# A change to a kernel

A Trainium2 kernel in raw Bass. Each change is traced through the code before it is run; then its result is given, and at the end why.

## The inputs

From the reference program:

~~~python
D_MODEL = 1024
BATCH = 1
SEQ = 256
DEPTH = 1
GRID_W = 64
CTX_LEN = 256
RET_HEADS = 4
RET_QK_DIM = 256
RET_V_DIM = 512
RET_QK_W = RET_HEADS * RET_QK_DIM
RET_V_W = RET_HEADS * RET_V_DIM
RET_CHUNK = 128
CONV_W = D_MODEL
CONV_K = 3
N_BRANCH = 2
N_GROUPS = 4
EXPERTS_PER_GROUP = 8
N_EXPERTS = N_GROUPS * EXPERTS_PER_GROUP
EXPERT_HIDDEN = 512
TOP_K_IN_GROUP = 2
ROPE_BASE = 10000.0
NORM_EPS = 1e-6
GN_EPS = 1e-5
OFF_Q = 0
OFF_K = OFF_Q + RET_QK_W
OFF_V = OFF_K + RET_QK_W
OFF_G = OFF_V + RET_V_W
OFF_CB = OFF_G + RET_V_W
OFF_CC = OFF_CB + CONV_W
OFF_CH = OFF_CC + CONV_W
OFF_GATE = OFF_CH + CONV_W
PROJ_W = OFF_GATE + N_BRANCH * D_MODEL
kernel_name = "hybrid_retention_shortconv_hmoe_dit"
_drawn_inputs = setup_inputs
def setup_inputs(seed: int = 0) -> dict:
    key = jax.random.key(seed)
    ks = jax.random.split(key, 24)
    nrm = jax.random.normal
    f32 = jnp.float32
    base_decay = -(5.0 + jnp.arange(RET_HEADS, dtype=f32)) * np.float32(np.log(2.0))
    return {
        'x': nrm(ks[0], (BATCH, SEQ, D_MODEL), f32),
        'c': nrm(ks[1], (BATCH, D_MODEL), f32),
        'ctx': nrm(ks[2], (BATCH, CTX_LEN, D_MODEL), f32),
        'c_ctx': nrm(ks[3], (D_MODEL,), f32),
        'w_mod': nrm(ks[4], (DEPTH, D_MODEL, 6 * D_MODEL), f32) * (0.5 * D_MODEL ** -0.5),
        'b_mod': nrm(ks[5], (DEPTH, 6 * D_MODEL), f32) * 0.02,
        'norm1_w': 1.0 + 0.02 * nrm(ks[6], (DEPTH, D_MODEL), f32),
        'norm2_w': 1.0 + 0.02 * nrm(ks[7], (DEPTH, D_MODEL), f32),
        'w_in': nrm(ks[8], (DEPTH, D_MODEL, PROJ_W), f32) * D_MODEL ** -0.5,
        'ret_log_decay': base_decay[None, None, :] + 0.1 * nrm(ks[9], (DEPTH, 2, RET_HEADS), f32),
        'ret_gn_w': 1.0 + 0.02 * nrm(ks[10], (DEPTH, RET_V_W), f32),
        'w_ret_o': nrm(ks[11], (DEPTH, RET_V_W, D_MODEL), f32) * RET_V_W ** -0.5,
        'conv_w': nrm(ks[12], (DEPTH, CONV_K, CONV_W), f32) * CONV_K ** -0.5,
        'w_conv_o': nrm(ks[13], (DEPTH, CONV_W, D_MODEL), f32) * CONV_W ** -0.5,
        'w_out': nrm(ks[14], (DEPTH, D_MODEL, D_MODEL), f32) * D_MODEL ** -0.5,
        'router_group_w': nrm(ks[15], (DEPTH, D_MODEL, N_GROUPS), f32) * D_MODEL ** -0.5,
        'router_group_b': 0.01 * nrm(ks[16], (DEPTH, N_GROUPS), f32),
        'router_expert_w': nrm(ks[17], (DEPTH, D_MODEL, N_EXPERTS), f32) * D_MODEL ** -0.5,
        'router_expert_b': 0.01 * nrm(ks[18], (DEPTH, N_EXPERTS), f32),
        'expert_w13': nrm(ks[19], (DEPTH, N_EXPERTS, D_MODEL, 2 * EXPERT_HIDDEN), f32) * D_MODEL ** -0.5,
        'expert_w2': nrm(ks[20], (DEPTH, N_EXPERTS, EXPERT_HIDDEN, D_MODEL), f32) * EXPERT_HIDDEN ** -0.5,
        'final_norm_w': 1.0 + 0.02 * nrm(ks[21], (D_MODEL,), f32),
    }
def setup_inputs(seed=0):
    import zlib
    import numpy as np
    out = dict(_drawn_inputs(seed))
    spreads = {}
    factors = {'norm1_w': 5.032,
     'norm2_w': 18.278,
     'ret_gn_w': 64.0,
     'router_group_b': 64.0,
     'router_expert_b': 64.0,
     'final_norm_w': 7.457}
    for name, (base, spread) in spreads.items():
        noise = np.random.default_rng([zlib.crc32(name.encode()), seed]).standard_normal(out[name].shape)
        drawn = base * np.exp(spread * noise) if base else spread * noise
        out[name] = jnp.asarray(drawn.astype(out[name].dtype))
    for name, factor in factors.items():
        out[name] = (out[name] * factor).astype(out[name].dtype)
    return out
~~~

## The kernel

This version passes the check below. Parts that the changes do not touch are left out, as marked.

~~~python
from contextlib import ExitStack
import numpy as np
import concourse.bass as bass
from concourse import mybir
F32 = mybir.dt.float32
F32R = mybir.dt.float32r
I32 = mybir.dt.int32
ACT = mybir.ActivationFunctionType
ALU = mybir.AluOpType
AX = mybir.AxisListType
P = 128
D = 1024
T = 256
GRID = 64
H = 4
QK = 256
DV = 512
KT = D // P
NE = 32
NG = 4
EPG = 8
HID = 512
CAP = 64
NORM_EPS = 1e-6
GN_EPS = 1e-5
BIG = 3.0e38
W_Q, W_K, W_V, W_G, W_CB, W_CC, W_CH, W_GATE = 0, 2, 4, 8, 12, 14, 16, 18
RAW = 3
HL = 2
HLB = 3
STEPS = ([("TV", 0), ("XT", 0), ("XT", 1), ("XT", 2)]
         + [(k, j) for j in range(4) for k in ("M", "MC")]
         + [("K", 0), ("Q", 0), ("V", 0), ("S", 0), ("G", 0), ("PV", 0), ("V", 1), ("M", 4), ("T", 0), ("RO", 0),
            ("M", 5), ("S", 1), ("G", 1), ("PV", 1), ("K", 1), ("M", 6), ("T", 1), ("RO", 1),
            ("M", 7), ("Q", 1), ("V", 2), ("S", 2), ("G", 2), ("PV", 2), ("V", 3), ("M", 8), ("T", 2), ("RO", 2),
            ("M", 9), ("S", 3), ("G", 3), ("PV", 3), ("CH", 0), ("M", 10), ("T", 3), ("RO", 3),
            ("CC", 0), ("CB", 0), ("CH", 1), ("CC", 1), ("CO", 0), ("CB", 1), ("GA", 0), ("CO", 1),
            ("GA", 1), ("GB", 0), ("M", 11), ("GB", 1), ("MB", 4), ("MB", 5), ("WO", 0), ("WO", 1),
            ("MA", 6), ("MA", 7), ("MB", 8), ("MB", 9), ("HT", 0), ("MA", 10), ("MA", 11), ("LG", 0), ("PS", 0)])
M_BANK = {4: 4, 5: 0, 6: 4, 7: 0, 8: 4, 9: 0, 10: 4}
CHUNKED = ("M", "K", "Q", "V", "G", "RO", "CH", "CC", "CB", "CO", "GA", "GB", "WO")
CHUNKS = [s for s in STEPS if s[0] in CHUNKED]
C0 = len(CHUNKS)
assert C0 % RAW == 0
ACT_KINDS = ("TV", "XT", "M", "K", "V", "S", "G", "PV", "T", "CH", "CB", "GA", "GB", "MA", "HT", "LG")
DVE_KINDS = ("TV", "XT", "MC", "MB", "K", "Q", "V", "S", "PV", "T", "RO", "CC", "CB", "CO", "GA", "GB",
             "WO", "HT", "LG", "PS")
def pe_count(step):
    return STEPS.index(step) + 1
def act_count(step):
    return sum(s[0] in ACT_KINDS for s in STEPS[:STEPS.index(step) + 1])
def dve_count(step):
    return sum(s[0] in DVE_KINDS for s in STEPS[:STEPS.index(step) + 1])
def block_kernel(nc, x, c, ctx_in, c_ctx, w_mod, b_mod, norm1_w, norm2_w, w_in, ret_log_decay, ret_gn_w,
# ... lines 55 to 57 left out
    with stack:
        def sem(name):
            return stack.enter_context(nc.semaphore(name))
        BASE = -(-nc.sbuf_base // 64) * 64
        def at(name, kib, shape, dt=F32):
            return nc.alloc_sbuf_tensor_at(name, shape, dt, offset=BASE + int(kib * 1024))
# ... lines 64 to 66 left out
        hxh = at("hxh", 112, [P, KT, T], F32R)
        hxl = at("hxl", 120, [P, KT, T], F32R)
        hch = at("hch", 128, [P, KT, T], F32R)
        hcl = at("hcl", 136, [P, KT, T], F32R)
# ... lines 71 to 83 left out
        yth = at("yth", 180, [P, 4, T], F32R)
        ytl = at("ytl", 184, [P, 4, T], F32R)
# ... lines 86 to 114 left out
        def small(name, shape, dt=F32):
            n = 1
            for s in shape[1:]:
                n *= s
            t = at(name, small_at[0], shape, dt)
            small_at[0] += -(-n * 4 // 32) * 32 / 1024
            return t
# ... lines 122 to 149 left out
        mask = at("mask", 175.5, [P, 2, NE])
        ps = stack.enter_context(nc.psum_tensor("ps", [P, 8, 512], F32))
        landed = [sem(f"landed{i}") for i in range(RAW)]
        hi_done, lo_done, chunk_done = sem("hi_done"), sem("lo_done"), sem("chunk_done")
        pe_step, act_step, dve_step = sem("pe_step"), sem("act_step"), sem("dve_step")
        act_chain, dve_chain = sem("act_chain"), sem("dve_chain")
        in_landed = {n: sem(f"in_{n}") for n in ("consts", "vecs", "x", "ctx", "decay", "xres", "norm2", "router", "finw")}
# ... lines 157 to 173 left out
        fin_ready = sem("fin_ready")
        def k_rows(w, rows=8):
            return w.rearrange("(k p) n -> p k n", p=P)
        w_in_v = k_rows(w_in[0])
# ... lines 178 to 182 left out
        w2_v = expert_w2[0].rearrange("e (k p) n -> e p k n", p=P)
        def wide(t):
            return t[:, :, :].rearrange("p (k a) n -> p k (a n)", a=2)
        def col512(v, j):
            return v[:, :, 512 * j:512 * (j + 1)]
        def chunk_source(kind, j):
            at_col = {"K": W_K, "Q": W_Q, "V": W_V, "G": W_G, "CB": W_CB, "CC": W_CC, "CH": W_CH,
                      "GA": W_GATE, "GB": W_GATE + 2}
            if kind == "M":
                return False, col512(w_mod_v, j)
            if kind == "WO":
                return False, col512(w_out_v, j)
            if kind == "RO":
                return True, w_ro_v[j]
            if kind == "CO":
                return True, w_co_v[j]
            return False, col512(w_in_v, at_col[kind] + j)
        class Chain:
            def __init__(self, eng, s):
                self.eng, self.s, self.n = eng, s, 0
            def link(self, ins):
                self.n += 1
                ins.then_inc(self.s, 1)
                self.eng.wait_ge(self.s, self.n)
        def split_hi(eng, raw_slot, lands, part_slot):
            eng.wait_ge(landed[raw_slot], lands)
            for half in range(2):
                k = slice(4 * half, 4 * half + 4)
                eng.activation(hi[part_slot][:, k, :], raw[raw_slot][:, k, :], ACT.Copy).then_inc(hi_done, 1)
        def split_lo(eng, j, raw_slot, part_slot):
            for half in range(2):
                k = slice(4 * half, 4 * half + 4)
                eng.wait_ge(hi_done, 2 * j + half + 1)
                eng.tensor_tensor(lo[part_slot][:, k, :], raw[raw_slot][:, k, :], hi[part_slot][:, k, :],
                                  ALU.subtract).then_inc(lo_done, 1)
        def mixer_slot_free(eng, j):
            if j >= HL:
                eng.wait_ge(pe_step, pe_count(CHUNKS[j - HL]))
        def mixer_hi(eng, j):
            mixer_slot_free(eng, j)
            split_hi(eng, j % RAW, 16 * (j // RAW + 1), j % HL)
        def mixer_lo(eng, j):
            mixer_slot_free(eng, j)
            split_lo(eng, j, j % RAW, j % HL)
        def first_half(i, s):
            return (i, 0) if isinstance(i, int) and i == 0 and s == 0 else (i, 3 * s - 1)
        def second_weights(i, s):
            return (i, 3 * s + 1)
        def number(r, place):
            return C0 + 3 * NE * r + 6 * place[0] + place[1]
        def lands_of(r, place):
            return 16 * (C0 // RAW + NE * r + 2 * place[0] + place[1] // RAW + 1)
        def expert_slot_free(eng, r, place):
            m = number(r, place) - C0
            if isinstance(m, int) and m < HLB:
                eng.wait_ge(pe_step, pe_count(CHUNKS[C0 - 2 + min(m, 1)]))
            else:
                eng.wait_ge(chunk_done, m - HLB + 1)
        def expert_hi(eng, r, place):
            expert_slot_free(eng, r, place)
            split_hi(eng, place[1] % RAW, lands_of(r, place), place[1] % HLB)
        def expert_lo(eng, r, place):
            expert_slot_free(eng, r, place)
            split_lo(eng, number(r, place), place[1] % RAW, place[1] % HLB)
        def nxt(place):
            return place[0], place[1] + 1
        block = stack.enter_context(nc.Block())
        @block.sync
        def _(sp):
            sp.dma_start(vrow[0:8, :], c[0].rearrange("(k p) -> k p", p=P)).then_inc(in_landed["vecs"], 16)
            sp.dma_start(vrow[8:16, :], c_ctx.rearrange("(k p) -> k p", p=P)).then_inc(in_landed["vecs"], 16)
            sp.dma_start(vrow[16:24, :], norm1_w[0].rearrange("(k p) -> k p", p=P)).then_inc(in_landed["vecs"], 16)
            sp.dma_start(vrow[24:40, :], ret_gn_w[0].rearrange("(k p) -> k p", p=P)).then_inc(in_landed["vecs"], 16)
            sp.dma_start(vrow[40:64, :], conv_w[0].rearrange("t (k p) -> (t k) p", p=P)).then_inc(in_landed["vecs"], 16)
            sp.dma_start(xtok[:, 0:2, :], x[0].rearrange("(b p) n -> p b n", p=P)).then_inc(in_landed["x"], 16)
            sp.dma_start(xtok[:, 2:4, :], ctx_in[0].rearrange("(b p) n -> p b n", p=P)).then_inc(in_landed["ctx"], 16)
            for j, (kind, n) in enumerate(CHUNKS):
                if j >= RAW:
                    sp.wait_ge(lo_done, 2 * (j - RAW) + 2)
                wide_chunk, src = chunk_source(kind, n)
                dst = wide(raw[j % RAW]) if wide_chunk else raw[j % RAW][:, :, :]
                sp.dma_start(dst, src).then_inc(landed[j % RAW], 16)
            def load(r, place, src):
                slot = place[1] % RAW
                sp.wait_ge(lo_done, 2 * number(r, place) - 2 * RAW + 2)
                wide_chunk = src.shape[1] == 4
                sp.dma_start(wide(raw[slot]) if wide_chunk else raw[slot][:, :, :], src).then_inc(landed[slot], 16)
            def one_round(r):
                def expert(i, s):
                    e = 2 * i + s
                    p13 = first_half(i, s)
                    load(r, p13, w13_v[e][:, :, 0:512])
                    load(r, nxt(p13), w13_v[e][:, :, 512:1024])
                    if not (isinstance(e, int) and e == 0):
                        load(r, second_weights(i, s), w2_v[e - 1])
                for s in range(2):
                    expert(0, s)
                with sp.Fori(1, NE // 2) as i:
                    for s in range(2):
                        expert(i, s)
                load(r, (NE // 2 - 1, 5), w2_v[NE - 1])
            one_round(0)
            sp.wait_ge(routed, 1)
            rounds = sp.value_load(rounds_i[0:1, 0:1], min_val=1, max_val=4)
            with sp.If(rounds > 1):
                with sp.Fori(1, rounds) as r:
                    one_round(r)
            for b in range(2):
                sp.wait_ge(fin_ready, b + 1)
                sp.dma_start(out[0, b * P:(b + 1) * P, :], hx2[:, b, :]).then_inc(out_done, 16)
            sp.wait_ge(out_done, 32)
        @block.gpsimd
        def _(pool):
            for n, (tile, shape) in enumerate(CONSTS):
                dst = {"ident": ident, "rope": rope, "dist": dist, "slot_no": slot_no, "ident2": ident2, "desc": desc}.get(tile)
                if dst is None:
                    continue
                lo_col = CONST_AT[tile]
                src = consts[:, lo_col:lo_col + shape]
                flat = dst[:] if len(dst.shape) == 2 else dst[:].rearrange(
                    "p a t -> p (a t)" if len(dst.shape) == 3 else "p a b t -> p (a b t)")
                pool.dma_start(flat, src).then_inc(in_landed["consts"], 16)
            pool.dma_start(selc[:, :], consts[0:5, CONST_AT["selc"]:CONST_AT["selc"] + 2]).then_inc(in_landed["consts"], 16)
            pool.dma_start(selm[:, :], consts[0:40, CONST_AT["selm"]:CONST_AT["selm"] + 8]).then_inc(biases_landed, 16)
            pool.dma_start(lgd[:, :], ret_log_decay[0].rearrange("d h -> (d h)").partition_broadcast(P))\
                .then_inc(in_landed["decay"], 16)
            pool.memset(eps[:, 0:1], NORM_EPS)
            pool.memset(eps[:, 1:2], GN_EPS).then_inc(made, 1)
            for j in range(4):
                if j >= 2:
                    pool.wait_ge(pe_step, pe_count(("MC", j - 2)))
                pool.dma_start(mrow[4:5, j % 2, :], b_mod[0:1, 512 * j:512 * (j + 1)]).then_inc(brow_landed[j % 2], 16)
            pool.wait_ge(pe_step, pe_count(("MC", 3)))
            pool.dma_start(mstack[32:40, :], b_mod[0, 2048:].rearrange("(r n) -> r n", n=512)).then_inc(biases_landed, 16)
            for j in range(4, 12):
                pool.wait_ge(act_step, act_count(("M", j)))
                pool.dma_start(mstack[4 * (j - 4):4 * (j - 3), :], mrow[0:4, 0, :]).then_inc(stacked, 16)
            pool.wait_ge(pe_step, pe_count(("GB", 1)))
            pool.dma_start(xres[:, :, :], x[0].rearrange("(b p) n -> p b n", p=P)).then_inc(in_landed["xres"], 16)
            pool.wait_ge(dve_step, dve_count(("GB", 1)))
            pool.wait_ge(act_step, act_count(("GB", 1)))
            pool.dma_start(norm2[:, :], norm2_w[0].partition_broadcast(P)).then_inc(in_landed["norm2"], 16)
            pool.dma_start(rw[:, :, 0:NG], router_group_w[0].rearrange("(k p) n -> p k n", p=P)).then_inc(in_landed["router"], 16)
            pool.dma_start(rw[:, :, NG:], router_expert_w[0].rearrange("(k p) n -> p k n", p=P)).then_inc(in_landed["router"], 16)
            pool.dma_start(rbias[:, 0:NG], router_group_b[0].partition_broadcast(P)).then_inc(in_landed["router"], 16)
            pool.dma_start(rbias[:, NG:], router_expert_b[0].partition_broadcast(P)).then_inc(in_landed["router"], 16)
            pool.dma_start(tri[:, :], consts[:, CONST_AT["tri"]:CONST_AT["tri"] + P]).then_inc(in_landed["router"], 16)
            pool.dma_start(ones[:, :], consts[:, CONST_AT["ones"]:CONST_AT["ones"] + P]).then_inc(in_landed["router"], 16)
            pool.memset(zrow[:, :], 0.0).then_inc(made, 1)
            pool.wait_ge(pe_step, pe_count(("MA", 11)))
            pool.dma_start(finw[:, :], final_norm_w.partition_broadcast(P)).then_inc(in_landed["finw"], 16)
        @block.tensor
        def _(pe):
            def after(act=None, dve=None):
                if act is not None:
                    pe.wait_ge(act_step, act_count(act))
                if dve is not None:
                    pe.wait_ge(dve_step, dve_count(dve))
            chunk_no = [0]
            def next_chunk():
                j = chunk_no[0]
                chunk_no[0] += 1
                pe.wait_ge(lo_done, 2 * j + 2)
                return hi[j % HL], lo[j % HL]
            def features_out(wh, wl, banks, operands, rows=8, tiles=4):
                for f in range(tiles):
                    col = slice(f * P, (f + 1) * P)
                    for o, (xh, xl, where) in enumerate(operands):
                        dst = banks(f, o)
                        for k in range(rows):
                            pe.matmul(dst, wh[:, k, col], xh[:, k, :], start=(k == 0), stop=False)
                            pe.matmul(dst, wh[:, k, col], xl[:, k, :], start=False, stop=False)
                            last = pe.matmul(dst, wl[:, k, col], xh[:, k, :], start=False, stop=(k == rows - 1))
                return last
            def tokens_out(dst, stat_h, stat_l, wh, wl):
                for k in range(8):
                    pe.matmul(dst, stat_h(k), wh[:, k, :], start=(k == 0), stop=False)
                    pe.matmul(dst, stat_l(k), wh[:, k, :], start=False, stop=False)
                    last = pe.matmul(dst, stat_h(k), wl[:, k, :], start=False, stop=(k == 7))
                return last
            def half_banks(first):
                return lambda f, o: ps[:, first + f // 2, T * (f % 2):T * (f % 2 + 1)]
            for step in STEPS:
# ... lines 366 to 380 left out
                elif kind == "M":
# ... lines 382 to 387 left out
                        7: (("K", 1), ("K", 1)), 8: (None, ("PV", 2)), 9: (("V", 3), None),
                        10: (None, ("PV", 3)), 11: (None, ("CO", 1))}.get(j, (("TV", 0), ("TV", 0)))
                    after(act=act_reader, dve=dve_reader)
                    for k in range(8):
                        pe.matmul(ps[0:4, bank, :], cs[:, k, :], wh[:, k, :], start=(k == 0), stop=False)
                        last = pe.matmul(ps[0:4, bank, :], cs[:, k, :], wl[:, k, :], start=False, stop=(k == 7))
                elif kind == "MC":
                    after(act=("M", j))
                    if j >= 1:
                        after(dve=("MC", j - 1))
# ... lines 398 to 410 left out
                elif kind == "K":
# ... lines 412 to 415 left out
                    else:
                        after(act=("M", 5), dve=("V", 1))
                    last = features_out(wh, wl, lambda f, o: ps[:, f, T * o:T * (o + 1)],
                                        [(hxh, hxl, 0), (hch, hcl, 1)])
                elif kind == "Q":
                    wh, wl = next_chunk()
                    if j == 1:
                        after(dve=("RO", 1))
                    last = features_out(wh, wl, half_banks(4), [(hxh, hxl, 0)])
                elif kind == "V":
                    wh, wl = next_chunk()
                    prev = {0: ("K", 0), 1: ("V", 0), 2: ("K", 1), 3: ("V", 2)}[j]
                    after(act=("M", 7) if j == 2 else prev, dve=prev)
                    for t in range(4):
                        sh, sl = (hxh, hxl) if t < 2 else (hch, hcl)
                        b = t % 2
                        last = tokens_out(ps[:, t, :], lambda k: sh[:, k, b * P:(b + 1) * P],
                                          lambda k: sl[:, k, b * P:(b + 1) * P], wh, wl)
                elif kind == "S":
                    after(act=("K", j // 2), dve=("Q", j // 2))
                    if j >= 1:
# ... lines 437 to 442 left out
                elif kind == "G":
                    wh, wl = next_chunk()
                    if j >= 1:
                        after(dve=("RO", j - 1))
                    last = features_out(wh, wl, half_banks(6), [(hxh, hxl, 0)])
                elif kind == "PV":
                    after(act=("V", j), dve=("S", j))
                    for b in range(2):
# ... lines 451 to 459 left out
                elif kind in ("RO", "CO"):
# ... lines 461 to 463 left out
                    else:
                        after(dve=("CB", j))
                        after(dve=("RO", 3) if j == 0 else ("CO", 0))
                    last = features_out(wide(wh), wide(wl), half_banks(4), [(yth, ytl, 0)], rows=4, tiles=8)
                elif kind in ("CH", "CC", "CB", "GA", "GB"):
                    wh, wl = next_chunk()
                    first, prev_act, prev_dve = {
# ... lines 471 to 475 left out
                    after(act=prev_act, dve=prev_dve)
                    if step == ("CH", 0):
                        after(act=("M", 9))
                    last = features_out(wh, wl, half_banks(first), [(hxh, hxl, 0)])
                elif kind == "WO":
                    wh, wl = next_chunk()
                    after(dve=("GB", 1))
                    after(act=("M", 11), dve=("CO", 1))
                    for b in range(2):
                        last = tokens_out(ps[:, 4 + 2 * j + b, :], lambda k: hch[:, k, b * P:(b + 1) * P],
                                          lambda k: hcl[:, k, b * P:(b + 1) * P], wh, wl)
                elif kind == "HT":
                    pe.wait_ge(hx2_ready, 1)
                    after(act=("MA", 7), dve=("MB", 9))
# ... lines 490 to 504 left out
                    pe.matmul(ps[:, 5, NE:2 * NE], ones[:, :], mask[:, 0, :], start=False, stop=True)
                    pe.matmul(ps[:, 5, 2 * NE:3 * NE], ones[:, :], mask[:, 0, :], start=True, stop=False)
                    last = pe.matmul(ps[:, 5, 2 * NE:3 * NE], ones[:, :], mask[:, 1, :], start=False, stop=True)
                last.then_inc(pe_step, 1)
            pe.wait_ge(made, 2)
            after(act=("MA", 11), dve=("PS", 0))
            for bank in range(4):
# ... lines 512 to 514 left out
                def gather(i):
                    pe.wait_ge(p_ready, g0 + i + 1)
                    for bank in range(2):
                        for k in range(4):
                            f = 4 * bank + k
                            for b in range(2):
                                last = pe.matmul(ps[:, 6 + bank, k * P:(k + 1) * P], hx2[:, b, f * P:(f + 1) * P],
                                                 pick[:, b, :], start=(b == 0), stop=(b == 1))
                        last.then_inc(g_full, 1)
# ... lines 524 to 545 left out
                def scatter(n, s):
                    pe.wait_ge(y_lo, 2 * n + 2)
                    pe.wait_ge(sel_ready, n + 1)
                    for b in range(2):
                        for half in range(2):
                            for part in (yh, yl):
                                last = pe.matmul(ps[:, 2 * b + half, :], sel[:, s, b * P:(b + 1) * P],
                                                 part[:, half, :], start=False, stop=False, skip_group_check=True)
                    last.then_inc(s_done, 1)
                def turn(n, s):
                    pe.wait_ge(hs_ready, 2 * n + 2)
                    for f in range(8):
                        last = pe.matmul(ps[:, 4, f * CAP:(f + 1) * CAP], hs[:, f // 4, (f % 4) * P:(f % 4 + 1) * P],
                                         ident2[:, :], start=True, stop=True)
                    last.then_inc(t_full, 1)
                    pe.wait_ge(pw_ready, n + 1)
                    for b in range(2):
                        last = pe.transpose(ps[:, 5, b * P:(b + 1) * P], pickw[:, s, b, :], ident[:, :])
                    last.then_inc(pt_full, 1)
# ... lines 565 to 612 left out
                    one_round(r)
        @block.scalar
        def _(act):
            pe_at = lambda step: act.wait_ge(pe_step, pe_count(step))
            dve_at = lambda step: act.wait_ge(dve_step, dve_count(step))
            steps_done = [0]
            ch = Chain(act, act_chain)
            def done(ins):
                ins.then_inc(act_step, 1)
                steps_done[0] += 1
                act.wait_ge(act_step, steps_done[0])
            act.wait_ge(made, 1)
            for t in range(4):
                act.wait_ge(in_landed["x" if t < 2 else "ctx"], 16)
                ch.link(act.activation(xnT[:, 0:2, :], xtok[:, t, :].rearrange("p (a n) -> p a n", a=2), ACT.Square,
                                       accum_out=stat[:, t:t + 1]))
            act.activation(stat[:, :], stat[:, :], ACT.Sqrt, scale=1.0 / D, bias=eps[:, 0:1]).then_inc(roots, 1)
            mixer_hi(act, 0)
            chunk = 0
            split = 1
            for step in STEPS:
                kind, j = step
                if kind in CHUNKED:
                    chunk += 1
                    if split < C0:
                        mixer_hi(act, split)
                        split += 1
                if kind == "TV":
                    dve_at(("TV", 0))
                    ch.link(act.activation(csilu[:, :], cols[:, 0:16], ACT.Silu))
# ... lines 643 to 727 left out
                def gathered_hi(i):
                    for bank in range(2):
                        act.wait_ge(g_full, 2 * (g0 + i) + bank + 1)
                        act.activation(xg[:, :, 4 * bank:4 * bank + 4, 0:CAP].rearrange("p s k c -> p k s c"),
                                       ps[:, 6 + bank, :].rearrange("p (k s c) -> p k s c", k=4, s=2),
                                       ACT.Copy).then_inc(x_hi, 1)
                def rows_hi(n, s, w2_place):
                    act.wait_ge(cw_ready, n + 1)
                    if not isinstance(n, int) or n > 0:
                        act.wait_ge(s_done, n)
                    for half in range(2):
                        if half == 0:
                            act.wait_ge(y_full, n + 1)
                        else:
                            act.wait_ge(chunk_done, number(r, w2_place) - C0 + 1)
                        act.activation(yh[:, half, :], ps[:, 6 + half, :], ACT.Copy, scale=cw[:, s:s + 1])\
                           .then_inc(y_hi, 1)
# ... lines 745 to 799 left out
                   .then_inc(roots, 1)
        @block.vector
        def _(dve):
            pe_at = lambda step: dve.wait_ge(pe_step, pe_count(step))
            act_at = lambda step: dve.wait_ge(act_step, act_count(step))
            steps_done = [0]
            ch = Chain(dve, dve_chain)
            L = ch.link
            V = dve
            def done(ins):
                ins.then_inc(dve_step, 1)
                steps_done[0] += 1
                dve.wait_ge(dve_step, steps_done[0])
            def quad(first):
                return ps[:, first:first + 2, :].rearrange("p a (b t) -> p (a b) t", b=2)
            V.wait_ge(roots, 1)
            L(V.reciprocal(stat[:, :], stat[:, :]))
            for t in range(4):
                V.tensor_scalar(xtok[:, t, :], xtok[:, t, :], stat[:, t:t + 1], None, ALU.mult).then_inc(xn_ready, 1)
            V.wait_ge(xn_ready, 4)
            mixer_lo(dve, 0)
            split = 1
            for step in STEPS:
                kind, j = step
                if kind in CHUNKED and split < C0:
                    mixer_lo(dve, split)
                    split += 1
                if kind == "TV":
                    pe_at(step)
                    done(V.tensor_copy(cols[:, :], ps[:, 5, 0:64]))
# ... lines 830 to 991 left out
                elif kind == "LG":
                    pe_at(step)
                    V.wait_ge(in_landed["router"], 96)
                    R = lambda a, b: rt[:, :, a:b]
                    B = lambda t, n: t.to_broadcast([P, 2, n])
# ... lines 997 to 999 left out
                    def top(values, n, m, key, at_key):
                        L(V.reduce_max(m, values, AX.X))
                        L(V.tensor_tensor(key, values, B(m, n), ALU.is_equal))
                        L(V.tensor_tensor(key, key, first_of[:, :, 0:n], ALU.mult))
                        L(V.reduce_max(at_key, key, AX.X))
                        L(V.tensor_tensor(key, key, B(at_key, n), ALU.is_equal))
# ... lines 1006 to 1047 left out
                def pick_pair(i):
                    if not isinstance(r, int) or not isinstance(i, int) or i > 0:
                        V.wait_ge(g_full, 2 * (g0 + i))
                    for s in range(2):
                        for b in range(2):
                            last = V.tensor_scalar(pick[:, b, CAP * s:CAP * (s + 1)], slot_no[:, 0:CAP],
                                                   posx[:, b, bass.ds(n0 + 2 * i + s, 1)], None, ALU.is_equal)
                    last.then_inc(p_ready, 1)
                def weigh(i, s):
                    n = n0 + 2 * i + s
                    if not isinstance(n, int) or n >= 2:
                        V.wait_ge(pt_full, n - 1)
                    for b in range(2):
                        last = V.tensor_scalar(pickw[:, s, b, :], slot_no[:, :], posx[:, b, bass.ds(n, 1)],
                                               combx[:, b, bass.ds(n, 1)], ALU.is_equal, ALU.mult)
                    last.then_inc(pw_ready, 1)
                def gathered_lo(i):
                    for bank in range(2):
                        V.wait_ge(x_hi, 2 * (g0 + i) + bank + 1)
                        k = slice(4 * bank, 4 * bank + 4)
                        V.tensor_tensor(xg[:, :, k, CAP:P].rearrange("p s k c -> p k s c"),
                                        ps[:, 6 + bank, :].rearrange("p (k s c) -> p k s c", k=4, s=2),
                                        xg[:, :, k, 0:CAP].rearrange("p s k c -> p k s c"), ALU.subtract).then_inc(x_lo, 1)
                def rows_lo(n, s):
                    for half in range(2):
                        V.wait_ge(y_hi, 2 * n + half + 1)
                        V.scalar_tensor_tensor(yl[:, half, :], ps[:, 6 + half, :], cw[:, s:s + 1], yh[:, half, :],
                                               ALU.mult, ALU.subtract).then_inc(y_lo, 1)
# ... lines 1076 to 1136 left out
CONSTS = [("ident", P), ("rope", 4 * T), ("dist", 2 * T), ("slot_no", P), ("ident2", CAP), ("desc", 8),
          ("tri", P), ("ones", P), ("selc", 2), ("selm", 8)]
CONST_AT = {}
for _name, _n in CONSTS:
    CONST_AT[_name] = sum(n for m, n in CONSTS[:len(CONST_AT)])
CONST_W = sum(n for _, n in CONSTS)
def constant_table():
    t = np.zeros((P, CONST_W), np.float32)
    def put(name, a):
        a = np.asarray(a, np.float32)
        a = a.reshape(a.shape[0], -1)
        t[:a.shape[0], CONST_AT[name]:CONST_AT[name] + a.shape[1]] = a
# ... lines 1149 to 1168 left out
_INS = ["x", "c", "ctx", "c_ctx", "w_mod", "b_mod", "norm1_w", "norm2_w", "w_in", "ret_log_decay", "ret_gn_w",
        "w_ret_o", "conv_w", "w_conv_o", "w_out", "router_group_w", "router_group_b", "router_expert_w",
        "router_expert_b", "expert_w13", "expert_w2", "final_norm_w"]
def kernel(**inputs):
# ... lines 1173 to 1176 left out
    for name in _INS + ["consts"]:
        a = constant_table() if name == "consts" else np.ascontiguousarray(inputs[name])
        arrays[f"in_{name}"] = a
        args.append(nc.dram_tensor(f"in_{name}", a.shape, mybir.dt.from_np(a.dtype), kind="ExternalInput").ap())
    out = nc.dram_tensor("out_0", (1, T, D), F32, kind="ExternalOutput").ap()
# ... lines 1182 to 1185 left out
~~~

## The check

Each version is built for the chip and then run in the instruction-level simulator with its race detector on. The run must end, and the outputs must be finite and agree with the reference within bounds. A version can fail by a data race, a semaphore race, a deadlock, NaN or inf, wrong values, a read of memory that it has not written, or a refusal by the build. The simulator fills memory that was never written with NaN and refuses most reads of bytes that still belong to an earlier tile. The race detector takes semaphore waits and drains, with what follows from them, as order. Queue order serves between TensorE's matmuls and transposes, except in the row-tile case below; on another engine it does not order a compute instruction's write after an earlier compute instruction's read, whatever the distance. It also counts as data races, when nothing orders them, two engines on one PSUM bank and 32-partition quadrant, reads included; two matmuls from different row tiles of one tiling mode into one bank and quadrant; and two Pool instructions in which different Q7 cores both read or both write the same 16 partitions, the cores being counted from each operand's start partition. A wait on an engine's compute instruction covers its earlier compute instructions. Most reads of SBUF or PSUM bytes last written under another tensor's name are refused, padding included.

## Change 1, to the kernel above

~~~diff
--- before.py
+++ after.py
@@ -26,14 +26,15 @@
 BIG = 3.0e38
 W_Q, W_K, W_V, W_G, W_CB, W_CC, W_CH, W_GATE = 0, 2, 4, 8, 12, 14, 16, 18
 RAW = 3
+AHEAD = 3
 HL = 2
 HLB = 3
 STEPS = ([("TV", 0), ("XT", 0), ("XT", 1), ("XT", 2)]
          + [(k, j) for j in range(4) for k in ("M", "MC")]
-         + [("K", 0), ("Q", 0), ("V", 0), ("S", 0), ("G", 0), ("PV", 0), ("V", 1), ("M", 4), ("T", 0), ("RO", 0),
-            ("M", 5), ("S", 1), ("G", 1), ("PV", 1), ("K", 1), ("M", 6), ("T", 1), ("RO", 1),
-            ("M", 7), ("Q", 1), ("V", 2), ("S", 2), ("G", 2), ("PV", 2), ("V", 3), ("M", 8), ("T", 2), ("RO", 2),
-            ("M", 9), ("S", 3), ("G", 3), ("PV", 3), ("CH", 0), ("M", 10), ("T", 3), ("RO", 3),
+         + [("K", 0), ("Q", 0), ("V", 0), ("S", 0), ("G", 0), ("PV", 0), ("V", 1), ("T", 0), ("M", 4), ("RO", 0),
+            ("M", 5), ("S", 1), ("G", 1), ("PV", 1), ("K", 1), ("T", 1), ("M", 6), ("RO", 1),
+            ("M", 7), ("Q", 1), ("V", 2), ("S", 2), ("G", 2), ("PV", 2), ("V", 3), ("T", 2), ("M", 8), ("RO", 2),
+            ("M", 9), ("S", 3), ("G", 3), ("PV", 3), ("CH", 0), ("T", 3), ("M", 10), ("RO", 3),
             ("CC", 0), ("CB", 0), ("CH", 1), ("CC", 1), ("CO", 0), ("CB", 1), ("GA", 0), ("CO", 1),
             ("GA", 1), ("GB", 0), ("M", 11), ("GB", 1), ("MB", 4), ("MB", 5), ("WO", 0), ("WO", 1),
             ("MA", 6), ("MA", 7), ("MB", 8), ("MB", 9), ("HT", 0), ("MA", 10), ("MA", 11), ("LG", 0), ("PS", 0)])
@@ -46,7 +47,7 @@
 DVE_KINDS = ("TV", "XT", "MC", "MB", "K", "Q", "V", "S", "PV", "T", "RO", "CC", "CB", "CO", "GA", "GB",
              "WO", "HT", "LG", "PS")
 def pe_count(step):
-    return STEPS.index(step) + 1
+    return sum(s[0] not in CHUNKED for s in STEPS[:STEPS.index(step) + 1])
 def act_count(step):
     return sum(s[0] in ACT_KINDS for s in STEPS[:STEPS.index(step) + 1])
 def dve_count(step):
@@ -150,7 +151,7 @@
         mask = at("mask", 175.5, [P, 2, NE])
         ps = stack.enter_context(nc.psum_tensor("ps", [P, 8, 512], F32))
         landed = [sem(f"landed{i}") for i in range(RAW)]
-        hi_done, lo_done, chunk_done = sem("hi_done"), sem("lo_done"), sem("chunk_done")
+        hi_done, lo_done, half_used, chunk_done = sem("hi_done"), sem("lo_done"), sem("half_used"), sem("chunk_done")
         pe_step, act_step, dve_step = sem("pe_step"), sem("act_step"), sem("dve_step")
         act_chain, dve_chain = sem("act_chain"), sem("dve_chain")
         in_landed = {n: sem(f"in_{n}") for n in ("consts", "vecs", "x", "ctx", "decay", "xres", "norm2", "router", "finw")}
@@ -204,26 +205,39 @@
                 self.n += 1
                 ins.then_inc(self.s, 1)
                 self.eng.wait_ge(self.s, self.n)
-        def split_hi(eng, raw_slot, lands, part_slot):
+        def wait_pe(eng, step):
+            if step[0] in CHUNKED:
+                eng.wait_ge(half_used, 2 * CHUNKS.index(step) + 2)
+            else:
+                eng.wait_ge(pe_step, pe_count(step))
+        def split_hi(eng, raw_slot, lands, part_slot, halves=(0, 1)):
             eng.wait_ge(landed[raw_slot], lands)
-            for half in range(2):
+            for half in halves:
                 k = slice(4 * half, 4 * half + 4)
                 eng.activation(hi[part_slot][:, k, :], raw[raw_slot][:, k, :], ACT.Copy).then_inc(hi_done, 1)
-        def split_lo(eng, j, raw_slot, part_slot):
-            for half in range(2):
+        def split_lo(eng, j, raw_slot, part_slot, halves=(0, 1)):
+            for half in halves:
                 k = slice(4 * half, 4 * half + 4)
                 eng.wait_ge(hi_done, 2 * j + half + 1)
                 eng.tensor_tensor(lo[part_slot][:, k, :], raw[raw_slot][:, k, :], hi[part_slot][:, k, :],
                                   ALU.subtract).then_inc(lo_done, 1)
-        def mixer_slot_free(eng, j):
-            if j >= HL:
-                eng.wait_ge(pe_step, pe_count(CHUNKS[j - HL]))
-        def mixer_hi(eng, j):
-            mixer_slot_free(eng, j)
-            split_hi(eng, j % RAW, 16 * (j // RAW + 1), j % HL)
-        def mixer_lo(eng, j):
-            mixer_slot_free(eng, j)
-            split_lo(eng, j, j % RAW, j % HL)
+        class MixerSplits:
+            def __init__(self, eng, is_hi):
+                self.eng, self.is_hi, self.half, self.chunk = eng, is_hi, 0, 0
+            def up_to(self, count):
+                while self.half < min(count, 2 * C0):
+                    j, half = self.half // 2, self.half % 2
+                    if j >= HL:
+                        self.eng.wait_ge(half_used, 2 * (j - HL) + half + 1)
+                    if self.is_hi:
+                        split_hi(self.eng, j % RAW, 16 * (j // RAW + 1), j % HL, (half,))
+                    else:
+                        split_lo(self.eng, j, j % RAW, j % HL, (half,))
+                    self.half += 1
+            def step(self, kind, j):
+                if kind in CHUNKED:
+                    self.chunk += 1
+                    self.up_to(2 * self.chunk + (2 if kind == "K" and j == 0 else AHEAD))
         def first_half(i, s):
             return (i, 0) if isinstance(i, int) and i == 0 and s == 0 else (i, 3 * s - 1)
         def second_weights(i, s):
@@ -235,7 +249,7 @@
         def expert_slot_free(eng, r, place):
             m = number(r, place) - C0
             if isinstance(m, int) and m < HLB:
-                eng.wait_ge(pe_step, pe_count(CHUNKS[C0 - 2 + min(m, 1)]))
+                wait_pe(eng, CHUNKS[C0 - 2 + min(m, 1)])
             else:
                 eng.wait_ge(chunk_done, m - HLB + 1)
         def expert_hi(eng, r, place):
@@ -310,14 +324,14 @@
             pool.memset(eps[:, 1:2], GN_EPS).then_inc(made, 1)
             for j in range(4):
                 if j >= 2:
-                    pool.wait_ge(pe_step, pe_count(("MC", j - 2)))
+                    wait_pe(pool, ("MC", j - 2))
                 pool.dma_start(mrow[4:5, j % 2, :], b_mod[0:1, 512 * j:512 * (j + 1)]).then_inc(brow_landed[j % 2], 16)
-            pool.wait_ge(pe_step, pe_count(("MC", 3)))
+            wait_pe(pool, ("MC", 3))
             pool.dma_start(mstack[32:40, :], b_mod[0, 2048:].rearrange("(r n) -> r n", n=512)).then_inc(biases_landed, 16)
             for j in range(4, 12):
                 pool.wait_ge(act_step, act_count(("M", j)))
                 pool.dma_start(mstack[4 * (j - 4):4 * (j - 3), :], mrow[0:4, 0, :]).then_inc(stacked, 16)
-            pool.wait_ge(pe_step, pe_count(("GB", 1)))
+            wait_pe(pool, ("GB", 1))
             pool.dma_start(xres[:, :, :], x[0].rearrange("(b p) n -> p b n", p=P)).then_inc(in_landed["xres"], 16)
             pool.wait_ge(dve_step, dve_count(("GB", 1)))
             pool.wait_ge(act_step, act_count(("GB", 1)))
@@ -329,7 +343,7 @@
             pool.dma_start(tri[:, :], consts[:, CONST_AT["tri"]:CONST_AT["tri"] + P]).then_inc(in_landed["router"], 16)
             pool.dma_start(ones[:, :], consts[:, CONST_AT["ones"]:CONST_AT["ones"] + P]).then_inc(in_landed["router"], 16)
             pool.memset(zrow[:, :], 0.0).then_inc(made, 1)
-            pool.wait_ge(pe_step, pe_count(("MA", 11)))
+            wait_pe(pool, ("MA", 11))
             pool.dma_start(finw[:, :], final_norm_w.partition_broadcast(P)).then_inc(in_landed["finw"], 16)
         @block.tensor
         def _(pe):
@@ -340,26 +354,40 @@
                     pe.wait_ge(dve_step, dve_count(dve))
             chunk_no = [0]
             def next_chunk():
-                j = chunk_no[0]
                 chunk_no[0] += 1
-                pe.wait_ge(lo_done, 2 * j + 2)
+                j = chunk_no[0] - 1
                 return hi[j % HL], lo[j % HL]
+            def rows_of(rows):
+                for k in range(rows):
+                    if k % (rows // 2) == 0:
+                        pe.wait_ge(lo_done, 2 * chunk_no[0] - 1 + k // (rows // 2))
+                    yield k
+            def half_end(last, k, rows):
+                if (k + 1) % (rows // 2) == 0:
+                    last.then_inc(half_used, 1)
             def features_out(wh, wl, banks, operands, rows=8, tiles=4):
-                for f in range(tiles):
-                    col = slice(f * P, (f + 1) * P)
-                    for o, (xh, xl, where) in enumerate(operands):
-                        dst = banks(f, o)
-                        for k in range(rows):
-                            pe.matmul(dst, wh[:, k, col], xh[:, k, :], start=(k == 0), stop=False)
-                            pe.matmul(dst, wh[:, k, col], xl[:, k, :], start=False, stop=False)
-                            last = pe.matmul(dst, wl[:, k, col], xh[:, k, :], start=False, stop=(k == rows - 1))
-                return last
-            def tokens_out(dst, stat_h, stat_l, wh, wl):
-                for k in range(8):
-                    pe.matmul(dst, stat_h(k), wh[:, k, :], start=(k == 0), stop=False)
-                    pe.matmul(dst, stat_l(k), wh[:, k, :], start=False, stop=False)
-                    last = pe.matmul(dst, stat_h(k), wl[:, k, :], start=False, stop=(k == 7))
-                return last
+                for k in rows_of(rows):
+                    for f in range(tiles):
+                        col = slice(f * P, (f + 1) * P)
+                        for o, (xh, xl) in enumerate(operands):
+                            dst = banks(f, o)
+                            clears = k == 0 and (o == 0 if len(operands) == 2 else f % 2 == 0)
+                            end = k == rows - 1
+                            pe.matmul(dst, wh[:, k, col], xh[:, k, :], start=clears, stop=False, skip_group_check=True)
+                            pe.matmul(dst, wh[:, k, col], xl[:, k, :], start=False, stop=False, skip_group_check=True)
+                            last = pe.matmul(dst, wl[:, k, col], xh[:, k, :], start=False, stop=end, skip_group_check=True)
+                    half_end(last, k, rows)
+                return None
+            def tokens_out(outs, wh, wl):
+                for k in rows_of(8):
+                    for dst, stat_h, stat_l in outs:
+                        pe.matmul(dst, stat_h(k), wh[:, k, :], start=(k == 0), stop=False)
+                        pe.matmul(dst, stat_l(k), wh[:, k, :], start=False, stop=False)
+                        last = pe.matmul(dst, stat_h(k), wl[:, k, :], start=False, stop=(k == 7))
+                    half_end(last, k, 8)
+                return None
+            def token_block(dst, parts, b):
+                return (dst, lambda k: parts[0][:, k, b * P:(b + 1) * P], lambda k: parts[1][:, k, b * P:(b + 1) * P])
             def half_banks(first):
                 return lambda f, o: ps[:, first + f // 2, T * (f % 2):T * (f % 2 + 1)]
             for step in STEPS:
@@ -388,9 +416,11 @@
                         7: (("K", 1), ("K", 1)), 8: (None, ("PV", 2)), 9: (("V", 3), None),
                         10: (None, ("PV", 3)), 11: (None, ("CO", 1))}.get(j, (("TV", 0), ("TV", 0)))
                     after(act=act_reader, dve=dve_reader)
-                    for k in range(8):
+                    for k in rows_of(8):
                         pe.matmul(ps[0:4, bank, :], cs[:, k, :], wh[:, k, :], start=(k == 0), stop=False)
                         last = pe.matmul(ps[0:4, bank, :], cs[:, k, :], wl[:, k, :], start=False, stop=(k == 7))
+                        half_end(last, k, 8)
+                    last = None
                 elif kind == "MC":
                     after(act=("M", j))
                     if j >= 1:
@@ -416,21 +446,18 @@
                     else:
                         after(act=("M", 5), dve=("V", 1))
                     last = features_out(wh, wl, lambda f, o: ps[:, f, T * o:T * (o + 1)],
-                                        [(hxh, hxl, 0), (hch, hcl, 1)])
+                                        [(hxh, hxl), (hch, hcl)])
                 elif kind == "Q":
                     wh, wl = next_chunk()
                     if j == 1:
                         after(dve=("RO", 1))
-                    last = features_out(wh, wl, half_banks(4), [(hxh, hxl, 0)])
+                    last = features_out(wh, wl, half_banks(4), [(hxh, hxl)])
                 elif kind == "V":
                     wh, wl = next_chunk()
                     prev = {0: ("K", 0), 1: ("V", 0), 2: ("K", 1), 3: ("V", 2)}[j]
                     after(act=("M", 7) if j == 2 else prev, dve=prev)
-                    for t in range(4):
-                        sh, sl = (hxh, hxl) if t < 2 else (hch, hcl)
-                        b = t % 2
-                        last = tokens_out(ps[:, t, :], lambda k: sh[:, k, b * P:(b + 1) * P],
-                                          lambda k: sl[:, k, b * P:(b + 1) * P], wh, wl)
+                    last = tokens_out([token_block(ps[:, t, :], (hxh, hxl) if t < 2 else (hch, hcl), t % 2)
+                                       for t in range(4)], wh, wl)
                 elif kind == "S":
                     after(act=("K", j // 2), dve=("Q", j // 2))
                     if j >= 1:
@@ -444,7 +471,7 @@
                     wh, wl = next_chunk()
                     if j >= 1:
                         after(dve=("RO", j - 1))
-                    last = features_out(wh, wl, half_banks(6), [(hxh, hxl, 0)])
+                    last = features_out(wh, wl, half_banks(6), [(hxh, hxl)])
                 elif kind == "PV":
                     after(act=("V", j), dve=("S", j))
                     for b in range(2):
@@ -464,7 +491,7 @@
                     else:
                         after(dve=("CB", j))
                         after(dve=("RO", 3) if j == 0 else ("CO", 0))
-                    last = features_out(wide(wh), wide(wl), half_banks(4), [(yth, ytl, 0)], rows=4, tiles=8)
+                    last = features_out(wide(wh), wide(wl), half_banks(4), [(yth, ytl)], rows=4, tiles=8)
                 elif kind in ("CH", "CC", "CB", "GA", "GB"):
                     wh, wl = next_chunk()
                     first, prev_act, prev_dve = {
@@ -476,14 +503,12 @@
                     after(act=prev_act, dve=prev_dve)
                     if step == ("CH", 0):
                         after(act=("M", 9))
-                    last = features_out(wh, wl, half_banks(first), [(hxh, hxl, 0)])
+                    last = features_out(wh, wl, half_banks(first), [(hxh, hxl)])
                 elif kind == "WO":
                     wh, wl = next_chunk()
                     after(dve=("GB", 1))
                     after(act=("M", 11), dve=("CO", 1))
-                    for b in range(2):
-                        last = tokens_out(ps[:, 4 + 2 * j + b, :], lambda k: hch[:, k, b * P:(b + 1) * P],
-                                          lambda k: hcl[:, k, b * P:(b + 1) * P], wh, wl)
+                    last = tokens_out([token_block(ps[:, 4 + 2 * j + b, :], (hch, hcl), b) for b in range(2)], wh, wl)
                 elif kind == "HT":
                     pe.wait_ge(hx2_ready, 1)
                     after(act=("MA", 7), dve=("MB", 9))
@@ -505,7 +530,8 @@
                     pe.matmul(ps[:, 5, NE:2 * NE], ones[:, :], mask[:, 0, :], start=False, stop=True)
                     pe.matmul(ps[:, 5, 2 * NE:3 * NE], ones[:, :], mask[:, 0, :], start=True, stop=False)
                     last = pe.matmul(ps[:, 5, 2 * NE:3 * NE], ones[:, :], mask[:, 1, :], start=False, stop=True)
-                last.then_inc(pe_step, 1)
+                if kind not in CHUNKED:
+                    last.then_inc(pe_step, 1)
             pe.wait_ge(made, 2)
             after(act=("MA", 11), dve=("PS", 0))
             for bank in range(4):
@@ -613,7 +639,7 @@
                     one_round(r)
         @block.scalar
         def _(act):
-            pe_at = lambda step: act.wait_ge(pe_step, pe_count(step))
+            pe_at = lambda step: wait_pe(act, step)
             dve_at = lambda step: act.wait_ge(dve_step, dve_count(step))
             steps_done = [0]
             ch = Chain(act, act_chain)
@@ -627,16 +653,11 @@
                 ch.link(act.activation(xnT[:, 0:2, :], xtok[:, t, :].rearrange("p (a n) -> p a n", a=2), ACT.Square,
                                        accum_out=stat[:, t:t + 1]))
             act.activation(stat[:, :], stat[:, :], ACT.Sqrt, scale=1.0 / D, bias=eps[:, 0:1]).then_inc(roots, 1)
-            mixer_hi(act, 0)
-            chunk = 0
-            split = 1
+            splits = MixerSplits(act, True)
+            splits.up_to(3)
             for step in STEPS:
                 kind, j = step
-                if kind in CHUNKED:
-                    chunk += 1
-                    if split < C0:
-                        mixer_hi(act, split)
-                        split += 1
+                splits.step(kind, j)
                 if kind == "TV":
                     dve_at(("TV", 0))
                     ch.link(act.activation(csilu[:, :], cols[:, 0:16], ACT.Silu))
@@ -800,7 +821,7 @@
                    .then_inc(roots, 1)
         @block.vector
         def _(dve):
-            pe_at = lambda step: dve.wait_ge(pe_step, pe_count(step))
+            pe_at = lambda step: wait_pe(dve, step)
             act_at = lambda step: dve.wait_ge(act_step, act_count(step))
             steps_done = [0]
             ch = Chain(dve, dve_chain)
@@ -817,13 +838,11 @@
             for t in range(4):
                 V.tensor_scalar(xtok[:, t, :], xtok[:, t, :], stat[:, t:t + 1], None, ALU.mult).then_inc(xn_ready, 1)
             V.wait_ge(xn_ready, 4)
-            mixer_lo(dve, 0)
-            split = 1
+            splits = MixerSplits(dve, False)
+            splits.up_to(3)
             for step in STEPS:
                 kind, j = step
-                if kind in CHUNKED and split < C0:
-                    mixer_lo(dve, split)
-                    split += 1
+                splits.step(kind, j)
                 if kind == "TV":
                     pe_at(step)
                     done(V.tensor_copy(cols[:, :], ps[:, 5, 0:64]))
~~~

### Trace

1. Hunks in order.
- Constants: `AHEAD = 3` is added. In STEPS each `("T", j)` moves before `("M", 4 + 2j)`, which touches PSUM bank 4 and the order of `act_step`.
- `pe_count` counts only steps outside CHUNKED.
- A semaphore `half_used` is added.
- `wait_pe` selects `half_used` or `pe_step`. `split_hi` and `split_lo` take `halves`. `MixerSplits` replaces `mixer_hi`/`mixer_lo` on `hi`, `lo`, `raw`, `hi_done` and `lo_done`.
- `expert_slot_free` and the Pool waits go through `wait_pe`.
- PE: `rows_of` waits on `lo_done` per half and `half_end` increments `half_used`. `features_out` and `tokens_out` put k outermost. The callers of K, Q, V, G, RO/CO, CH..GB and WO follow.
- The `pe_step` increment is limited to unchunked kinds.
- ACT and DVE: `pe_at` and the split calls change.

2. Semaphore counts. CHUNKS holds 12 M, 2 K, 2 Q, 4 V, 4 G, 4 RO and 14 of CH, CC, CB, CO, GA, GB and WO, so C0 = 42, and 42 % 3 = 0. Chunk j raises `half_used` to 2j+1 and 2j+2. `wait_pe` asks for `2 * CHUNKS.index(step) + 2`, the second half of that step. The last value is 84. Only PE increments it, and the Trainium skill (TensorE page) states that MATMULs start and complete in program order, so the value is a prefix of PE work. For `("MC", 1)` `pe_count` counts TV, XT×3, MC0 and MC1 = 6, which matches six increments. Each (kind, j) pair occurs once, so `index` is unambiguous.

3. Can the lazy wait in `rows_of` use the wrong chunk number? `next_chunk` makes `chunk_no` j+1 first. At k = 0 the wait is `2*(j+1) - 1 + 0` = 2j+1, and at the middle row 2j+2. With rows=8 the middle is k=4. With rows=4 it is k=2, and `wide` folds two 512-column rows into one, so wide rows 0–1 are hi rows 0–3, the same half that the split writes. `half_end` fires at k=3 and 7, or 1 and 3. The halves agree.

4. Does a half get overwritten while PE reads it? Half h of chunk j waits for `2 * (j - HL) + half + 1`. For j=2, half 0 the value is 1: M0 has used rows 0–3 of slot 0. For j=41, half 1 it is 80, which is chunk 39's second half. Every row of a half is read by all f and o before the increment, because k is outermost. Both `hi` on ACT and `lo` on DVE carry this wait. `raw[j % 3]` is reloaded by SP after `lo_done >= 2(j-3)+2`, after both readers, since lo waits on hi. Slot reuse holds.

5. Does running ahead close a cycle? At chunk index i, `self.chunk` is i+1 and the count is 2i+5, so the furthest half is 2i+4, the first half of chunk i+2, which waits for `half_used >= 2i+1`: the first half of the current chunk on PE.
- PE's first half of chunk i needs `lo_done` 2i+1. The previous call made 2i+3 halves.
- The printed `after` calls of that step name earlier steps, which ACT and DVE have finished before they arrive.
- Raw: chunk i+2 needs `lo_done` 2(i-1)+2 = 2i, already made.
- At ("K", 0), i=4, the count is 12, whose last half waits only for 8, M3 complete. Q0 follows with count 15: halves 12 and 13 need 9 and 10 (K0), and half 14 needs 11 (Q0's first half).
- At the end the count is capped at 84. No cycle shows.

6. The preamble calls `up_to(3)`: halves 0, 1 and 2, so `hi[1]` and `lo[1]` rows 0–3 are now written before TV. Could these bytes still be an early tensor's? The addresses of `hi` and `lo` are in left-out lines. `hxh` starts at 112 KiB, and three raw slots plus two hi and two lo slots of 16 KiB are exactly 112 KiB, which is consistent with private space but not proved.

7. PSUM bits with k outermost. K writes `ps[:, f, T*o:T*(o+1)]` with `clears` at k=0, o=0. The Trainium skill's PSUM page says `first_mm` clears the whole bank's bits on the written quadrants. Then o=1 finds clear bits and overwrites its half, and later rows add. With one operand, f=0 clears bank first, f=1 fills its other half, f=2 clears the next bank. RO has tiles=8, banks 4–7, the same pattern. The clear comes before any partial sum in that bank, so none is lost. In `tokens_out` each dst is a whole bank, with `start=(k == 0)` once each. V's four banks 0–3 and WO's pairs 4–5 and 6–7 are disjoint. The lambdas of `token_block` capture function arguments, so b and parts are not late-bound.

8. Bank waits stay in front: each `after` precedes `rows_of`. M sets `last = None`, and the final increment is skipped for chunked kinds, so None is never dereferenced. S, PV, T, MC, XT, TV, HT, LG, PS, MA and MB still increment `pe_step`.

9. The reorder. M4 writes bank 4 and ACT evacuates it; RO0 writes banks 4–7 next. Before, ACT did M4 and then T0, so an `act_step` wait for T0 covered the M4 read. Now ACT does T0 first. Does RO still wait for M4's reader? `lo_done` does not help: RO's first half is split during V1, and its second during step M4, before ACT's evacuation. So the order must come from RO's own `after`, in the left-out lines 461–463. If it names only T, PE and ACT meet on bank 4. The printed neighbours name M readers explicitly: K1 `act=("M", 5)`, CH0 `act=("M", 9)`, WO `act=("M", 11)`. The printed text does not settle this one.

10. M against T's readers: M8 waits for `(None, ("PV", 2))`, and M10 for PV3. T's banks are left out, so whether T touches bank 4 is not shown; a T that waited for M's reader would now hang. That too cannot be read here.

11. Hand-over to the experts: m=0 takes slot 0 after chunk 40, m=1 and 2 after chunk 41, through `half_used` 82 and 84. `lo_done` reaches 84 = 2·C0, as `number` assumes. Pool's wait for GB1 turns into `half_used`, which covers earlier PE work as well.

12. Weighing. The half-slot counts, accumulation bits and wait order all close. The riskiest new access is RO's write of bank 4 right after M; its closing line would be RO's unprinted `after`. If that wait is missing, the failure would be a data race on bank 4. On the printed lines a pass is the forecast, with clear doubt.

Verdict before the run: it passes the check (chance of passing: 59 in 100).

### Result

The version passed the check.

## Why change 1 passed

A near version failed with a semaphore race:

~~~text
SemaphoreRace: PE (I-599) increments semaphore 107:pe_step from 4 to 5 and is not ordered after Activation (I-5649)'s wait for it >= 3, which can be met by PE (I-568) (incremented it to 3) and also by this update: on hardware the wait may pass after either.
~~~

From that version to this one (the hunks that bear on the fault; 6 others are left out):

~~~diff
--- before.py
+++ after.py
@@ -48,5 +48,5 @@
              "WO", "HT", "LG", "PS")
 def pe_count(step):
-    return STEPS.index(step) + 1
+    return sum(s[0] not in CHUNKED for s in STEPS[:STEPS.index(step) + 1])
 def act_count(step):
     return sum(s[0] in ACT_KINDS for s in STEPS[:STEPS.index(step) + 1])
@@ -206,4 +206,9 @@
                 ins.then_inc(self.s, 1)
                 self.eng.wait_ge(self.s, self.n)
+        def wait_pe(eng, step):
+            if step[0] in CHUNKED:
+                eng.wait_ge(half_used, 2 * CHUNKS.index(step) + 2)
+            else:
+                eng.wait_ge(pe_step, pe_count(step))
         def split_hi(eng, raw_slot, lands, part_slot, halves=(0, 1)):
             eng.wait_ge(landed[raw_slot], lands)
@@ -373,5 +378,5 @@
                             last = pe.matmul(dst, wl[:, k, col], xh[:, k, :], start=False, stop=end, skip_group_check=True)
                     half_end(last, k, rows)
-                return pe.nop()
+                return None
             def tokens_out(outs, wh, wl):
                 for k in rows_of(8):
@@ -381,5 +386,5 @@
                         last = pe.matmul(dst, stat_h(k), wl[:, k, :], start=False, stop=(k == 7))
                     half_end(last, k, 8)
-                return pe.nop()
+                return None
             def token_block(dst, parts, b):
                 return (dst, lambda k: parts[0][:, k, b * P:(b + 1) * P], lambda k: parts[1][:, k, b * P:(b + 1) * P])
@@ -416,5 +421,5 @@
                         last = pe.matmul(ps[0:4, bank, :], cs[:, k, :], wl[:, k, :], start=False, stop=(k == 7))
                         half_end(last, k, 8)
-                    last = pe.nop()
+                    last = None
                 elif kind == "MC":
                     after(act=("M", j))
@@ -526,5 +531,6 @@
                     pe.matmul(ps[:, 5, 2 * NE:3 * NE], ones[:, :], mask[:, 0, :], start=True, stop=False)
                     last = pe.matmul(ps[:, 5, 2 * NE:3 * NE], ones[:, :], mask[:, 1, :], start=False, stop=True)
-                last.then_inc(pe_step, 1)
+                if kind not in CHUNKED:
+                    last.then_inc(pe_step, 1)
             pe.wait_ge(made, 2)
             after(act=("MA", 11), dve=("PS", 0))
@@ -634,5 +640,5 @@
         @block.scalar
         def _(act):
-            pe_at = lambda step: act.wait_ge(pe_step, pe_count(step))
+            pe_at = lambda step: wait_pe(act, step)
             dve_at = lambda step: act.wait_ge(dve_step, dve_count(step))
             steps_done = [0]
@@ -816,5 +822,5 @@
         @block.vector
         def _(dve):
-            pe_at = lambda step: dve.wait_ge(pe_step, pe_count(step))
+            pe_at = lambda step: wait_pe(dve, step)
             act_at = lambda step: dve.wait_ge(act_step, act_count(step))
             steps_done = [0]
~~~

The change could most easily have broken where a chunked step reports to its waiters. Its last matmul in each half now carries `half_used`, where in the printed branches the step's last matmul carried `pe_step` before.

The near version put that increment on `pe.nop()`. With its `STEPS.index(step) + 1`, TV, XT 0, XT 1 and XT 2 give 1 to 4, and M 0's nop takes 4 to 5: very likely I-599. ACT's wait for 3 is XT 1's. The message says the nop's update could also meet it.

The Trainium skill's PSUM page gives the rule: a nop runs on the sequencer, which waits only for earlier instructions to be dispatched, so its increment can fire while matmuls are in flight.

Here `if kind not in CHUNKED:` keeps `pe_step` on the other steps. `last.then_inc(half_used, 1)` sits on a matmul, and MATMULs complete in program order. `pe_count` leaves chunked steps out, and `wait_pe` sends waits for them to `half_used`. In the kernel before the change, every printed chunked branch ended in a matmul that carried the increment.

On a chip. No chip run of this version is shown, and a pass in the simulator leaves that open.

The trace in hindsight. The forecast was right. Steps 2 and 8 decided it: in-order MATMUL completion and no `pe_step` increment on chunked kinds. Neither step said that an increment on a nop with no wait or drain before it is not ordered after the matmuls and transposes ahead of it, the point on which the near version fell.

A slip, step 5: "The previous call made 2i+3 halves". For Q 0, i = 5, K 0's call makes 12, not 13; PE's first half needs 11, so nothing changes.

Steps 6, 9 and 10 rested on left-out lines. In the simulator the pass settles all three: no foreign read, no race on bank 4 and no hang. Which line orders RO 0 after M 4's reader stays unprinted.

To carry over. When a change takes a semaphore increment off a matmul, check that its new carrier is an engine instruction or an explicit drain, and not a nop unless a wait or drain that covers the matmul stands before it, and that the counts and every wait follow the increments that remain.
